# A change to a kernel

A Trainium2 kernel in Tile. Each change is traced through the code before it is run; then its result is given, and at the end why.

## The inputs

From the reference program:

~~~python
D_MODEL = 1024
BATCH = 1
SEQ = 256
DEPTH = 2
GRID_W = 64
HEAD_DIM = 64
ROPE_THETA = 10000.0
NEG_INF = -1e30
LN_EPS = 1e-5
A_HEADS = 8
A_KV_HEADS = 2
A_WINDOW = 128
A_BLOCK = 128
B_HEADS = 8
B_KH = 8
B_KW = 16
B_QW = 16
C_HEADS = 4
C_VDIM = 2 * HEAD_DIM
C_BLOCK = 128
D_WIDTH = 512
D_BLOCKS = 8
D_CONV = 4
LRU_C = 8.0
N_BRANCH = 4
BRANCH_W = 512
PEER_HEADS = 8
PEER_KEYS = 128
PEER_N = PEER_KEYS * PEER_KEYS
PEER_QDIM = 256
PEER_TOPK = 16
PEER_CHUNK = 128
ALPHA = (2.0 * DEPTH) ** 0.25
BETA = (8.0 * DEPTH) ** -0.25
A_Q = A_HEADS * HEAD_DIM
A_KV = A_KV_HEADS * HEAD_DIM
B_QKV = B_HEADS * HEAD_DIM
C_QK = C_HEADS * 2 * HEAD_DIM
C_V = C_HEADS * C_VDIM
GATE_COLS = N_BRANCH * D_MODEL
IN_SPLITS = (A_Q, A_KV, A_KV, B_QKV, B_QKV, B_QKV, C_QK, C_QK, C_V, D_WIDTH, D_WIDTH, GATE_COLS)
IN_COLS = A_Q + 2 * A_KV + 3 * B_QKV + 2 * C_QK + C_V + 2 * D_WIDTH + GATE_COLS
kernel_name = 'hybrid_gated_encoder'
~~~

The reference program's inputs, by name, type and shape:

~~~text
x: float32 [1, 256, 1024]
c: float32 [1, 1024]
w_ada: float32 [2, 1024, 6144]
b_ada: float32 [2, 6144]
w_in: float32 [2, 1024, 8960]
b_gate: float32 [2, 4096]
a_sink: float32 [2, 8]
b_rpb: float32 [2, 8, 15, 31]
c_lambda: float32 [2, 4, 64]
c_norm_g: float32 [2, 512]
d_conv_w: float32 [2, 4, 512]
d_conv_b: float32 [2, 512]
d_wa: float32 [2, 2, 8, 64, 64]
d_ba: float32 [2, 2, 512]
d_wx: float32 [2, 2, 8, 64, 64]
d_bx: float32 [2, 2, 512]
d_lam: float32 [2, 2, 512]
w_branch: float32 [2, 4, 512, 1024]
w_out: float32 [2, 1024, 1024]
ln_g: float32 [2, 2, 1024]
ln_b: float32 [2, 2, 1024]
p_wq: float32 [2, 1024, 2048]
p_subkeys: float32 [2, 8, 2, 128, 128]
p_u: float32 [2, 16384, 1024]
p_v: float32 [2, 16384, 1024]
~~~

## The kernel

This version passes the check below. Parts that the changes do not touch are left out, as marked.

~~~python
import math
from collections import deque
from contextlib import ExitStack
import numpy as np
import concourse.bass as bass
import concourse.tile as tile
from concourse import mybir
F32 = mybir.dt.float32
F32R = mybir.dt.float32r
BF = mybir.dt.bfloat16
I32 = mybir.dt.int32
U32 = mybir.dt.uint32
AF = mybir.ActivationFunctionType
OP = mybir.AluOpType
AX = mybir.AxisListType.X
DEPTH, T, D = 2, 256, 1024
NC8 = 8
ALPHA = (2.0 * DEPTH) ** 0.25
EPS = 1e-5
NEG = -1e30
P_BADA, P_BG, P_LNG, P_LNB = 0, 96, 160, 192
P_NG, P_CW, P_CB, P_BA, P_BX, P_LAM = 224, 232, 264, 272, 288, 304
NPRM = 320
C_ID, C_PERM, C_IOTA, C_COS, C_SIN, C_MA, C_MB = 0, 128, 256, 384, 640, 896, 1152
NCST = 1216
AQ, AK, AV, BQ, BK, BV, CQ, CK, CV, DX, DG, GATE = 0, 4, 5, 6, 10, 14, 18, 22, 26, 30, 34, 38
class Background:
    def __init__(self, width):
        self.active, self.pending = [None] * width, deque()
    def add(self, make):
        self.pending.append(make)
    def step(self, lane):
        if self.active[lane] is None:
            if not self.pending:
                return None
            self.active[lane] = self.pending.popleft()(lane)
        try:
            return next(self.active[lane])
        except StopIteration:
            self.active[lane] = None
            return 0.0
    def round(self):
        return any([self.step(i) is not None for i in range(len(self.active))])
    def run(self, budget):
        while budget > 0:
            c = self.step(0)
            if c is None:
                return 0.0
            budget -= c
        return -budget
class Job:
    def __init__(self, src=None, mm=None, post=None, func=None, ada=None, pre=None):
        self.src, self.mm, self.post, self.func, self.ada, self.pre = src, mm, post, func, ada, pre
        self.ready = False
def hybrid_encoder(tc, A, stop=None, dump=None):
    nc = tc.nc
    es = ExitStack()
    with es:
        es.enter_context(tc.manual_schedule())
        pp = es.enter_context(tc.tile_pool(name="persist", bufs=1))
        big = es.enter_context(tc.tile_pool(name="big", bufs=1))
        hp = es.enter_context(tc.tile_pool(name="hp", bufs=1))
        st = es.enter_context(tc.tile_pool(name="stream", bufs=2))
        wk = es.enter_context(tc.tile_pool(name="work", bufs=2))
        dr = es.enter_context(tc.tile_pool(name="dram", bufs=1, space=bass.MemoryType.DRAM))
        ps = es.enter_context(tc.tile_pool(name="psum", bufs=1, space=bass.MemoryType.PSUM))
        _body(tc, nc, A, pp, big, hp, st, wk, ps, dr, stop, dump)
def _body(tc, nc, A, pp, big, hp, st, wk, ps, dr, stop, dump):
    V, S, PE = nc.vector, nc.scalar, nc.tensor
    def bank(k, shape, dt=F32, name="bk"):
        return ps.tile(shape, dt, name=f"{name}{k}", tag=f"k{k}")
    prm = pp.tile([128, NPRM], F32, name="prm")
    nc.sync.dma_start(prm, A["prm"])
    xd = dr.tile([128, NC8, T], F32, name="xd")
    mods = [pp.tile([128, 48], F32, name=f"mods{l}") for l in range(DEPTH)]
    sink = pp.tile([128, 16], F32, name="sink")
    lam = pp.tile([128, DEPTH], F32, name="lamv")
    cst = pp.tile([128, 896], F32, name="cst")
    ident, perm, iota = (cst[:, o:o + 128] for o in (C_ID, C_PERM, C_IOTA))
    cos, sin = cst[:, C_COS:C_COS + T], cst[:, C_SIN:C_SIN + T]
    mska = pp.tile([128, 2, 128], BF, name="mska")
    mskb = pp.tile([128, 64], BF, name="mskb")
    idbf = pp.tile([128, 128], BF, name="idbf")
    ones = pp.tile([128, 1], F32, name="ones")
    sp2 = pp.tile([128, 16], F32, name="sp2")
    spn = pp.tile([128, 16], F32, name="spn")
    hba = pp.tile([128, 32], F32, name="hba")
    hbg = pp.tile([128, 64], F32, name="hbg")
    fold = pp.tile([128, 2, 2, NC8], F32, name="fold")
    opsc = pp.tile([128, NC8], F32, name="opsc")
    state = {}
    def make_cact():
        cact = wk.tile([128, D], F32, name="cact", tag="cx", bufs=1)
        nc.sync.dma_start(cact, bass.AP(tensor=A["c"].tensor, offset=A["c"].offset, ap=[[0, 128], [1, D]]))
        for k in range(4):
            x = cact[:, k * T:(k + 1) * T]
            th = wk.tile([128, T], F32, name="silu", tag="t1k", bufs=5)
            S.activation(th, x, AF.Tanh, scale=0.5)
            V.scalar_tensor_tensor(x, th, 1.0, x, op0=OP.add, op1=OP.mult)
            V.tensor_scalar(x, x, 0.5, None, op0=OP.mult)
        state["cact"] = cact
    make_cact()
    def late_setup():
        nc.sync.dma_start(cst, A["cst"][:, :896])
        tmp = big.tile([128, 320], F32, name="masks", tag="gA")
        nc.sync.dma_start(tmp, A["cst"][:, 896:])
        for t, n in ((sink, "a_sink"),):
            nc.sync.dma_start(t, bass.AP(tensor=A[n].tensor, offset=A[n].offset, ap=[[0, 128], [1, 16]]))
        V.tensor_copy(mska, tmp[:, :256].rearrange("p (a b) -> p a b", a=2))
        V.tensor_copy(mskb, tmp[:, 256:])
# ... lines 111 to 114 left out
        lt = big.tile([128, DEPTH, 2, 2, 64], F32, name="lamt", tag="gB0")
        nc.sync.dma_start(lt.rearrange("p l a b d -> p (l a b d)"),
                          bass.AP(tensor=A["c_lambda"].tensor, offset=A["c_lambda"].offset, ap=[[0, 128], [1, DEPTH * 256]]))
        d2 = big.tile([128, DEPTH * 2, 64], F32, name="lamd", tag="gB1")
        V.tensor_tensor(d2, lt.rearrange("p l a b d -> p (l a) b d")[:, :, 0], lt.rearrange("p l a b d -> p (l a) b d")[:, :, 1], op=OP.mult)
        s4 = wk.tile([128, DEPTH, 2], F32, name="lams", tag="tiny")
        V.tensor_reduce(s4.rearrange("p l a -> p (l a)"), d2, AX, OP.add)
        e4 = wk.tile([128, DEPTH, 2], F32, name="lame", tag="tiny")
        S.activation(e4, s4, AF.Exp)
        for l in range(DEPTH):
            V.tensor_tensor(lam[:, l:l + 1], e4[:, l, 0:1], e4[:, l, 1:2], op=OP.subtract)
            V.tensor_scalar(lam[:, l:l + 1], lam[:, l:l + 1], 0.8 - 0.6 * math.exp(-0.3 * l), None, op0=OP.add)
        lm = prm[:, P_LAM:P_LAM + 16]
        w = wk.tile([128, 6, 16], F32, name="sp", tag="tiny")
# ... lines 129 to 144 left out
    def drain():
        while any([b.round() for b in bgs.values()]):
            pass
    def drained(b):
        while b.round():
            pass
    def split_hi(hi, src, scale=1.0):
        S.activation(hi, src, AF.Copy, scale=scale)
    def split_lo(lo, src, hi):
        V.tensor_tensor(lo, src, hi.bitcast(F32), op=OP.subtract)
    def prod(out, whi, wlo, xhi, xlo, n, start=True, stop=True):
        for c in range(n):
            PE.matmul(out, whi(c), xhi(c), start=start and c == 0, stop=False)
            PE.matmul(out, whi(c), xlo(c), start=False, stop=False)
            PE.matmul(out, wlo(c), xhi(c), start=False, stop=stop and c == n - 1)
    def ada_job(l, n):
        def f(raw):
            V.tensor_tensor_reduce(out=raw, in0=raw, in1=state["cact"], scale=1.0,
                                   scalar=prm[:, P_BADA + 48 * l + n:P_BADA + 48 * l + n + 1],
                                   op0=OP.mult, op1=OP.add, accum_out=mods[l][:, n:n + 1])
        return Job(src=A["w_ada"][l, n], ada=f)
    def new_h():
        hi = hp.tile([128, NC8, T], F32R, name="hhi")
        lo = hp.tile([128, NC8, T], F32R, name="hlo")
        return hi, lo
    def stats(r, stp, first, last):
        sq = wk.tile([128, T], F32, name="sq", tag="t1k", bufs=5)
        S.activation(sq, r, AF.Square)
        for i, a in enumerate((r, sq)):
            for t in range(2):
                PE.matmul(stp[:, 2 * i + t:2 * i + t + 1], a[:, t * 128:(t + 1) * 128], ones,
                          start=first and i == 0 and t == 0, stop=last and i == 1 and t == 1, skip_group_check=True)
    def rsqrt(y, v, n):
        w = wk.tile([128, 3, n], F32, name="newton", tag="newton")
        V.tensor_scalar(w[:, 0].bitcast(I32), v.bitcast(I32), -0.5, float(0x5f3759df), op0=OP.mult, op1=OP.add)
        V.tensor_scalar(w[:, 1], v, 0.5, None, op0=OP.mult)
        for k in range(4):
            V.tensor_tensor(w[:, 2], w[:, 0], w[:, 0], op=OP.mult)
            V.tensor_tensor(w[:, 2], w[:, 2], w[:, 1], op=OP.mult)
            V.scalar_tensor_tensor(w[:, 0] if k < 3 else y, w[:, 2], 1.5, w[:, 0], op0=OP.subtract, op1=OP.mult)
    def bcast_col(out, col):
        PE.transpose(out, col.to_broadcast([128, 128]), ident)
    def norm(stp, r, emit):
        w = wk.tile([128, 4, 2], F32, name="lnw", tag="lnw")
        V.tensor_scalar(w[:, 0], stp[:, 0:2], 1.0 / D, None, op0=OP.mult)
        V.tensor_tensor(w[:, 1], w[:, 0], w[:, 0], op=OP.mult)
        V.scalar_tensor_tensor(w[:, 2], stp[:, 2:4], 1.0 / D, w[:, 1], op0=OP.mult, op1=OP.subtract)
        V.tensor_scalar(w[:, 2], w[:, 2], 0.0, EPS, op0=OP.max, op1=OP.add)
        rs = wk.tile([128, 2, 2], F32, name="rs", tag="rs")
        rsqrt(rs[:, 0], w[:, 2], 2)
        V.scalar_tensor_tensor(rs[:, 1], w[:, 0], -1.0, rs[:, 0], op0=OP.mult, op1=OP.mult)
        b = bank(6, [128, 2, T], name="lnb")
        for i in range(2):
            for t in range(2):
                bcast_col(b[:, i, t * 128:(t + 1) * 128], rs[:, i, t:t + 1])
        for m in range(NC8):
            t1 = wk.tile([128, T], F32, name="lnt", tag="t1k", bufs=5)
            V.tensor_tensor(t1, r[:, m], b[:, 0], op=OP.mult)
            V.tensor_tensor(t1, t1, b[:, 1], op=OP.add)
            emit(m, t1)
    def norm_to_h(stp, r, hi, lo, sc, sh, g, b):
        V.tensor_scalar(fold[:, 1, 0], g, ALPHA, None, op0=OP.mult)
        V.tensor_scalar(fold[:, 1, 1], b, ALPHA, None, op0=OP.mult)
        V.tensor_scalar(opsc, sc, 1.0, None, op0=OP.add)
# ... lines 209 to 211 left out
        def emit(m, t2):
            h = wk.tile([128, T], F32, name="hf", tag="t1k", bufs=5)
            S.activation(h, t2, AF.Identity, scale=fold[:, 0, 0, m:m + 1], bias=fold[:, 0, 1, m:m + 1])
            split_hi(hi[:, m], h)
            split_lo(lo[:, m], h, hi[:, m])
            S.activation(t2, t2, AF.Identity, scale=fold[:, 1, 0, m:m + 1], bias=fold[:, 1, 1, m:m + 1])
            S.dma_start(xd[:, m], t2)
        norm(stp, r, emit)
    jobs = []
    def start_chunk(m):
        if m == 0:
            state["h"] = new_h()
        hi, lo = state["h"]
        x = state["x"][:, m]
        V.tensor_scalar(opsc[:, m:m + 1], mods[0][:, 8 + m:9 + m], 1.0, None, op0=OP.add)
        h = wk.tile([128, T], F32, name="hf", tag="t1k", bufs=5)
        S.activation(h, x, AF.Identity, scale=opsc[:, m:m + 1], bias=mods[0][:, m:m + 1])
        split_hi(hi[:, m], h)
        split_lo(lo[:, m], h, hi[:, m])
    def start_x():
        x = big.tile([128, NC8, T], F32, name="x0", tag="gB1")
        nc.sync.dma_start(x, A["x"])
        state["x"] = x
    def start_end():
        x = state["x"]
        S.activation(x, x, AF.Copy, scale=ALPHA)
        S.dma_start(xd, x)
    def layer(l):
        pv = lambda o, w=1: prm[:, o:o + w]
        def mix_begin():
            m = big.tile([128, 64, T], F32, name="mixA", tag="gA")
            state["m"] = m
            state["bh"] = big.tile([128, 2, 16, T], F32R, name="mixB", tag="gB0")
            state["gt"] = big.tile([128, 32, T], F32, name="mixG", tag="gB1")
            state["sb"] = 0
            mf = m.rearrange("p a b -> p (a b)")
            state["wblk"] = mf[:, 55 * 256:63 * 256].rearrange("p (k j) -> p k j", k=16)
            nc.sync.dma_start(state["wblk"], A["d_w"][l])
            state["dxp"] = mf[:, 34 * 256:34 * 256 + 4 * 260].rearrange("p (c t) -> p c t", c=4)
            V.memset(state["dxp"][:, :, 0:2], 0.0)
            V.memset(state["dxp"][:, :, 258:259], 0.0)
        def sbank(shape, name):
            state["sb"] ^= 1
            return bank(3 + state["sb"], shape, name=name)
        def w_in_job(n, post):
            def mm(hi, lo):
                out = bank(state["pk"], [128, T], name="main")
                state["pk"] ^= 1
                state["out"] = out
                xh, xl = state["h"]
                prod(out, lambda c: hi[:, c], lambda c: lo[:, c], lambda c: xh[:, c], lambda c: xl[:, c], NC8)
                return out
            return Job(src=A["w_in"][l, n], mm=mm, post=post)
        def rope_post(n, slot, scale):
            def post(out):
                raw = wk.tile([128, T], F32, name="ropex", tag="t1k", bufs=5)
                S.activation(raw, out, AF.Copy, scale=scale)
                def gen(lane):
                    yield 0.0
                    rot = bank(2, [128, T], name="rot")
                    PE.matmul(rot, perm, raw, start=True, stop=True)
                    dst = state["m"][:, slot]
                    V.tensor_tensor(dst, raw, cos, op=OP.mult)
                    t2 = wk.tile([128, T], F32, name="ropet", tag="t1k", bufs=5)
                    V.tensor_tensor(t2, rot, sin, op=OP.mult)
                    V.tensor_tensor(dst, dst, t2, op=OP.add)
                bgs["small"].add(gen)
            return post
        def copy_post(slot, scale=1.0):
            def post(out):
                S.activation(state["m"][:, slot], out, AF.Copy, scale=scale)
            return post
        def v_post(dst):
            def post(out):
                raw = wk.tile([128, T], F32, name="vx", tag="t1k", bufs=5)
                S.activation(raw, out, AF.Copy)
                def gen(lane):
                    yield 0.0
                    p = bank(2, [128, 2, 128], name="vt")
                    for t in range(2):
                        PE.transpose(p[:, t], raw[:, t * 128:(t + 1) * 128], ident)
                    V.tensor_copy(dst(), p)
                bgs["small"].add(gen)
            return post
        def vdst(slot, n, k):
            def f():
                v = state["m"][:, slot:slot + n].rearrange("p a b -> p (a b)").rearrange("p (t e) -> p t e", t=2)
                return v[:, :, k * 128:(k + 1) * 128]
            return f
        def vtok(slot, n):
            return state["m"][:, slot:slot + n].rearrange("p a b -> p (a b)").rearrange("p (t e) -> p t e", t=2)
        def bsplit(src, k, scale=1.0):
            bh = state["bh"]
            split_hi(bh[:, 0, k], src)
            split_lo(bh[:, 1, k], src, bh[:, 0, k])
        def to_keys(e):
            pt = bank(5, [128, 2, T], name="pt")
            for t in range(2):
                for kc in range(2):
                    PE.transpose(pt[:, kc, t * 128:(t + 1) * 128], e[:, t, kc * 128:(kc + 1) * 128], ident)
            pts = wk.tile([128, 2, T], F32, name="pts", tag="pts", bufs=2)
            S.activation(pts, pt, AF.Copy)
            return pts
        def values(o, vsl, pts):
            for kc in range(2):
                PE.matmul(o, vsl(kc), pts[:, kc], start=kc == 0, stop=kc == 1)
        def scores(s, q, k, pb, mask):
            for t in range(2):
                PE.matmul(s[:, t], q[pb:pb + 64, t * 128:(t + 1) * 128], k[pb:pb + 64], start=True, stop=mask is None)
                if mask is not None:
                    mask(s, t)
        def mask_a(s, t):
            PE.matmul(s[:, t, 128 * (1 - t):128 * (2 - t)], idbf, mska[:, t], start=False, stop=True)
        def mask_b(s, t):
            PE.matmul(s[:, t].rearrange("p (a b) -> p a b", a=4), idbf, mskb[:, None, :].to_broadcast([128, 4, 64]), start=False, stop=True)
        def pair(lane, branch, c):
# ... lines 328 to 330 left out
            for g in range(2):
# ... lines 332 to 344 left out
                w = wk.tile([128, 5, 2], F32, name="aw", tag=f"aw{lane}", bufs=2)
                e = wk.tile([128, 2, T], F32, name="e", tag=f"e{lane}", bufs=1)
# ... lines 347 to 371 left out
        def load_bias():
            b = state["m"][:, 39:55].rearrange("p a b -> p (a b)").rearrange("p (t h k) -> p t h k", h=8, t=2)
            state["bias"] = b
            for t in range(2):
                nc.sync.dma_start(b[:, t].rearrange("p h k -> p (h k)"), A["rpb"][l, t])
        def head_c(lane, c):
            m = state["m"]
            e = []
            w = wk.tile([128, 2, 5, 2], F32, name="cw", tag="cw", bufs=2)
            for g in range(2):
# ... lines 382 to 385 left out
                e.append(wk.tile([128, 2, T], F32, name="e", tag=f"e{g}", bufs=1))
# ... lines 387 to 396 left out
            def tail(lane):
                yield 0.0
                o = bank(6 + c % 2, [128, T], name="oc")
                values(o, lambda kc: vtok(26, 4)[:, kc, 128 * c:128 * c + 128], pts)
                od = m[:, 13 + c]
                S.activation(od, o, AF.Copy)
                sq = wk.tile([128, T], F32, name="sqc", tag="t1k", bufs=5)
# ... lines 404 to 408 left out
                ms = wk.tile([128, 2, 2], F32, name="msc", tag="cms", bufs=2)
# ... lines 410 to 415 left out
                ng = wk.tile([128, 1], F32, name="ngc", tag="cng", bufs=2)
# ... lines 417 to 420 left out
        def lru(lane):
# ... lines 422 to 425 left out
            for c in range(4):
                cw = lambda k: pv(P_CW + 16 * l + 4 * k + c)
                V.tensor_scalar(xc[:, c], dxp[:, c, 0:T], cw(0), pv(P_CB + 4 * l + c), op0=OP.mult, op1=OP.add)
                for k in range(1, 4):
# ... lines 430 to 432 left out
            for d in range(2):
                for c in range(4):
# ... lines 435 to 437 left out
                    col = 8 * l + 4 * d + c
                    S.activation(tr[:, c], z[:, 0], AF.Tanh, scale=0.5, bias=hba[:, col:col + 1])
                    S.activation(ti[:, c], z[:, 1], AF.Tanh, scale=0.5, bias=hba[:, 16 + col:16 + col + 1])
                    S.activation(aa[:, c], tr[:, c], AF.Exp, scale=spn[:, col:col + 1], bias=spn[:, col:col + 1])
                    S.activation(tr[:, c], tr[:, c], AF.Tanh, scale=sp2[:, col:col + 1], bias=sp2[:, col:col + 1])
                    V.scalar_tensor_tensor(ti[:, c], ti[:, c], 1.0, xc[:, c], op0=OP.add, op1=OP.mult)
                    yield 1.4
                S.activation(tr, tr, AF.Sqrt)
                yield 1.3
                for c in range(4):
                    V.scalar_tensor_tensor(tr[:, c], aa[:, c], 1.0, tr[:, c], op0=OP.add, op1=OP.mult)
                    V.scalar_tensor_tensor(tr[:, c], tr[:, c], 0.5, ti[:, c], op0=OP.mult, op1=OP.mult)
                    dst = hf[:, c] if d == 0 else ti[:, c]
                    f = (lambda a: a) if d == 0 else (lambda a: a[:, ::-1])
                    V.tensor_tensor_scan(f(dst), f(aa[:, c]), f(tr[:, c]), 0.0, OP.mult, OP.add)
                    if d == 1:
                        V.tensor_tensor(hf[:, c], hf[:, c], ti[:, c], op=OP.add)
                    yield 1.5
            dg = m[:, 30:34]
            S.activation(dg, dg, AF.Gelu_apprx_tanh)
            yield 1.0
            for c in range(4):
                V.tensor_tensor(hf[:, c], hf[:, c], dg[:, c], op=OP.mult)
                bsplit(hf[:, c], 12 + c)
                yield 1.0
        jobs.append(Job(func=mix_begin))
        for c in range(4):
            def dxpost(out, c=c):
                S.activation(state["dxp"][:, c, 2:2 + T], out, AF.Copy)
            jobs.append(w_in_job(DX + c, dxpost))
        for c in range(4):
            jobs.append(w_in_job(DG + c, copy_post(30 + c)))
        jobs.append(Job(func=lambda: bgs["lru"].add(lru)))
        for c in range(4):
            jobs.append(w_in_job(AQ + c, rope_post(AQ + c, c, 0.125)))
        jobs.append(w_in_job(AK, rope_post(AK, 4, 1.0)))
        jobs.append(w_in_job(AV, v_post(vdst(21, 1, 0))))
        def a_ready():
            for c in range(4):
                bgs["attn"].add(lambda lane, c=c: pair(lane, 0, c))
        for c in range(4):
            jobs.append(w_in_job(BQ + c, copy_post(5 + c, 0.125)))
            if c == 1:
                jobs.append(Job(func=a_ready))
        for c in range(4):
            jobs.append(w_in_job(BK + c, copy_post(9 + c)))
        for c in range(4):
            jobs.append(w_in_job(BV + c, v_post(vdst(22, 4, c))))
        for c in range(4):
            jobs.append(w_in_job(CQ + c, rope_post(CQ + c, 13 + c, 0.125)))
            if c == 1:
                def b_ready():
                    drained(bgs["lru"])
                    load_bias()
                    for c in range(4):
                        bgs["attn"].add(lambda lane, c=c: pair(lane, 1, c))
                jobs.append(Job(func=b_ready))
        for c in range(4):
            jobs.append(w_in_job(CK + c, rope_post(CK + c, 17 + c, 1.0)))
        for c in range(4):
            jobs.append(w_in_job(CV + c, v_post(vdst(26, 4, c))))
        def gate_post(k):
            def post(out):
                S.activation(state["gt"][:, k], out, AF.Tanh, scale=0.5, bias=hbg[:, 32 * l + k:32 * l + k + 1])
            return post
        for k in range(32):
            jobs.append(w_in_job(GATE + k, gate_post(k)))
            if k == 3:
                def c_ready():
                    drained(bgs["attn"])
                    def heads(lane):
                        for c in range(4):
                            yield from head_c(lane, c)
                            yield 0.0
                    bgs["attn"].add(heads)
                jobs.append(Job(func=c_ready))
        def merge_begin():
            drain()
            state["mx"] = new_h()
            state["acc"] = None
            state["r"] = state["m"][:, 5:13]
            nc.sync.dma_start(state["r"], xd)
        jobs.append(Job(func=merge_begin))
        def branch_job(m, half):
            def mm(hi, lo):
                out = bank(state["pk"], [128, 2, T], name="main")
                state["pk"] ^= 1
                bh = state["bh"]
                for b in range(2):
                    o = 4 * (2 * half + b)
                    prod(out[:, b], lambda c: hi[:, 4 * b + c], lambda c: lo[:, 4 * b + c],
                         lambda c: bh[:, 0, o + c], lambda c: bh[:, 1, o + c], 4)
                return out
            def post(out):
                gt = state["gt"]
                t = [wk.tile([128, T], F32, name="gm", tag="t1k", bufs=5) for _ in range(2)]
                for b in range(2):
                    V.scalar_tensor_tensor(t[b], gt[:, 8 * (2 * half + b) + m], 1.0, out[:, b], op0=OP.add, op1=OP.mult)
                if half == 0:
                    acc = wk.tile([128, T], F32, name="gacc", tag="t1k", bufs=5)
                    V.tensor_tensor(acc, t[0], t[1], op=OP.add)
                    state["acc"] = acc
                else:
                    acc = state["acc"]
                    V.tensor_tensor(acc, acc, t[0], op=OP.add)
                    V.tensor_tensor(acc, acc, t[1], op=OP.add)
                    xh, xl = state["mx"]
                    split_hi(xh[:, m], acc, scale=0.5)
                    V.scalar_tensor_tensor(xl[:, m], acc, 0.5, xh[:, m].bitcast(F32), op0=OP.mult, op1=OP.subtract)
            return Job(src=A["w_br"][l, m, half], mm=mm, post=post)
        for m in range(NC8):
            for half in range(2):
                jobs.append(branch_job(m, half))
        def out_begin():
            state["st"] = bank(7, [128, 4], name="lnst")
        def out_job(m):
            def mm(hi, lo):
                out = bank(state["pk"], [128, T], name="main")
                state["pk"] ^= 1
                xh, xl = state["mx"]
                prod(out, lambda c: hi[:, c], lambda c: lo[:, c], lambda c: xh[:, c], lambda c: xl[:, c], NC8)
                return out
            def post(out):
                r = state["r"][:, m]
                V.scalar_tensor_tensor(r, out, mods[l][:, 16 + m:17 + m], r, op0=OP.mult, op1=OP.add)
                stats(r, state["st"], m == 0, m == NC8 - 1)
            return Job(src=A["w_out"][l, m], mm=mm, post=post)
        jobs.append(Job(func=out_begin))
        for m in range(NC8):
            jobs.append(out_job(m))
        def ln1():
            state["h"] = new_h()
            hi, lo = state["h"]
            norm_to_h(state["st"], state["r"], hi, lo, mods[l][:, 32:40], mods[l][:, 24:32],
                      pv(P_LNG + 16 * l, 8), pv(P_LNB + 16 * l, 8))
        jobs.append(Job(func=ln1))
        def peer_begin():
            state["GA"] = big.tile([128, 64, T], F32, name="GA", tag="gA")
            sk = big.tile([128, 16, 128], F32, name="subk", tag="gB0")
            nc.sync.dma_start(sk, A["subk"][l])
            state["sk"] = sk
            tk = big.tile([128, 8192], F32, name="topk", tag="gB1")
            o = 0
            def take(shape, dt=F32):
                nonlocal o
                n = int(np.prod(shape))
                a = tk[:, o:o + n]
                o += n
                if dt != F32:
                    a = a.bitcast(dt)
                if len(shape) == 2:
                    return a.rearrange("p (a b) -> p a b", a=shape[0])
                if len(shape) == 3:
                    return a.rearrange("p (a b c) -> p a b c", a=shape[0], b=shape[1])
                return a
# ... lines 593 to 600 left out
            ijg = wk.tile([128, 3, T], F32, name="ijg", tag="cx", bufs=1)
# ... lines 602 to 606 left out
        jobs.append(Job(func=peer_begin))
        def top16(sets):
            for val, vals, idx, rep in sets:
                V.max(vals[:, 0:8], val)
            for val, vals, idx, rep in sets:
                V.match_replace(rep, vals[:, 0:8], val, -3e38)
            for val, vals, idx, rep in sets:
                V.max(vals[:, 8:16], rep)
            for val, vals, idx, rep in sets:
                V.max_index(idx[:, 0:8], vals[:, 0:8], val)
            for val, vals, idx, rep in sets:
                V.max_index(idx[:, 8:16], vals[:, 8:16], rep)
        def scores_gen(k, q):
            def gen(lane):
                tk = state["tk"]
                yield 0.0
                sp = bank(2, [128, 2, 128], name="ssc")
                for t in range(2):
                    PE.matmul(sp[:, t], q[:, t * 128:(t + 1) * 128], state["sk"][:, k], start=True, stop=True)
                s = tk["s"][k]
                S.activation(s, sp, AF.Copy)
                def top(lane):
                    top16([(s[:, t], tk["sv"][t][:, k], tk["si"][t][:, k], tk["rep"][t]) for t in range(2)])
                    yield 2.05
                bgs["topk"].add(top)
            return gen
        def select_gen(t):
# ... lines 634 to 646 left out
            sm = wk.tile([128, 2, 8], F32, name="gsum", tag="tiny")
# ... lines 648 to 676 left out
        def slots(lo, hi):
            out = []
            for a, b, key in ((0, 64, "GA"), (64, 96, "GB0"), (96, 128, "GB1")):
                x, y = max(a, lo), min(b, hi)
                if x < y:
                    out.append(state[key][:, x - a:y - a])
            return out
        def weights_gen():
            NB = 4
            def onehots(t0):
                a = wk.tile([128, NB, 128], F32, name="oha", tag=f"e{t0 // NB % 2}", bufs=1)
                b = wk.tile([128, NB, 128], F32, name="ohb", tag="pts", bufs=2)
                for k in range(NB):
                    t = t0 + k
                    V.tensor_scalar(a[:, k], iota, state["iT"][:, t:t + 1], state["gT"][:, t:t + 1], op0=OP.is_equal, op1=OP.mult)
                    V.tensor_scalar(b[:, k], iota, state["jT"][:, t:t + 1], None, op0=OP.is_equal)
                return a, b
            state["GB0"] = big.tile([128, 32, T], F32, name="GB0", tag="gB0")
            state["GB1"] = big.tile([128, 32, T], F32, name="GB1", tag="gB1")
# ... lines 696 to 718 left out
        def topk_all(lane):
            for t in range(2):
                yield from select_gen(t)
            yield from weights_gen()
        def wq_job(k):
            def mm(hi, lo):
                out = bank(state["pk"], [128, T], name="main")
                state["pk"] ^= 1
                xh, xl = state["h"]
                prod(out, lambda c: hi[:, c], lambda c: lo[:, c], lambda c: xh[:, c], lambda c: xl[:, c], NC8)
                return out
            def post(out):
                q = wk.tile([128, T], F32, name="qf", tag="t1k", bufs=5)
                S.activation(q, out, AF.Copy)
                bgs["small"].add(scores_gen(k, q))
                if k == 15:
                    drained(bgs["small"])
                    bgs["topk"].add(topk_all)
            return Job(src=A["p_wq"][l, k], mm=mm, post=post)
        for k in range(16):
            jobs.append(wq_job(k))
        def u_job(j):
            def mm(hi, lo):
                out = bank(state["pk"], [128, T], name="main")
                state["pk"] ^= 1
                xh, xl = state["h"]
                prod(out, lambda c: hi[:, c], lambda c: lo[:, c], lambda c: xh[:, c], lambda c: xl[:, c], NC8)
                return out
            def post(out):
                while j >= 64 and state["GB0"] is None:
                    bgs["topk"].step(0)
                dst = slots(j, j + 1)[0][:, 0]
                n = state["tok"]
                if n:
                    t = wk.tile([128, T], F32, name="gel", tag="t1k", bufs=5)
                    S.activation(t[:, :n], out[:, :n], AF.Gelu_apprx_tanh)
                    if n < T:
                        S.activation(dst[:, n:], out[:, n:], AF.Gelu_apprx_tanh)
                    V.tensor_tensor(dst[:, :n], dst[:, :n], t[:, :n], op=OP.mult)
                else:
                    S.activation(dst, out, AF.Gelu_apprx_tanh)
                state["jc"] = j + 1
            return Job(src=A["p_u"][l, j], mm=mm, post=post)
        for j in range(128):
            jobs.append(u_job(j))
        def v_begin():
            drain()
            if l + 1 < DEPTH:
                make_cact()
            state["acc4"] = [bank(k, [128, 2, T], name="vacc") for k in range(4)]
            state["pk"] = 0
        jobs.append(Job(func=v_begin))
        def v_job(j):
            def pre():
                src = slots(j, j + 1)[0][:, 0]
                w2 = wk.tile([128, 2, T], F32R, name="wv", tag=f"e{j % 2}", bufs=1)
                split_hi(w2[:, 0], src)
                split_lo(w2[:, 1], src, w2[:, 0])
                state["wv", j] = w2
            def mm(hi, lo):
                w2 = state.pop(("wv", j))
                wh, wl = w2[:, 0], w2[:, 1]
                for m in range(NC8):
                    o = state["acc4"][m // 2][:, m % 2]
                    s0 = j == 0 and m % 2 == 0
                    PE.matmul(o, hi[:, m], wh, start=s0, stop=False, skip_group_check=True)
                    PE.matmul(o, hi[:, m], wl, start=False, stop=False, skip_group_check=True)
                    PE.matmul(o, lo[:, m], wh, start=False, stop=j == 127, skip_group_check=True)
                return None
            return Job(src=A["p_v"][l, j], mm=mm, pre=pre)
        def load_r():
            r = big.tile([128, NC8, T], F32, name="r2", tag="gA")
            nc.sync.dma_start(r, xd)
            state["r"] = r
        for j in range(128):
            jobs.append(v_job(j))
            if l + 1 < DEPTH and j % 2 == 1 and j // 2 < 48:
                jobs.append(ada_job(l + 1, j // 2))
            if j == 110:
                jobs.append(Job(func=load_r))
        def ln2():
            stp = bank(7, [128, 4], name="lnst")
            r = state["r"]
            for m in range(NC8):
                V.scalar_tensor_tensor(r[:, m], state["acc4"][m // 2][:, m % 2], mods[l][:, 40 + m:41 + m], r[:, m],
                                       op0=OP.mult, op1=OP.add)
                stats(r[:, m], stp, m == 0, m == NC8 - 1)
            g, b = pv(P_LNG + 16 * l + 8, 8), pv(P_LNB + 16 * l + 8, 8)
            if l + 1 < DEPTH:
                state["h"] = new_h()
                hi, lo = state["h"]
                norm_to_h(stp, r, hi, lo, mods[l + 1][:, 8:16], mods[l + 1][:, 0:8], g, b)
            else:
                def emit(m, t2):
                    o = wk.tile([128, T], F32, name="of", tag="t1k", bufs=5)
                    S.activation(o, t2, AF.Identity, scale=g[:, m:m + 1], bias=b[:, m:m + 1])
                    nc.sync.dma_start(A["out"][:, m], o)
                norm(stp, r, emit)
        jobs.append(Job(func=ln2))
    state["pk"] = 0
    jobs.append(Job(func=start_x))
    for m in range(NC8):
        jobs.append(ada_job(0, 8 + m))
        jobs.append(ada_job(0, m))
        jobs.append(Job(func=lambda m=m: start_chunk(m)))
    jobs.append(Job(func=start_end))
    jobs.append(Job(func=late_setup))
    a = len(jobs)
    for l in range(DEPTH):
        layer(l)
    rest = [16 + m for m in range(8)] + [24 + m for m in range(24)]
    out, k = jobs[:a], 0
    for i, j in enumerate(jobs[a:]):
        out.append(j)
        if j.src is not None and j.mm is not None and k < len(rest) and i % 2 == 1:
            out.append(ada_job(0, rest[k]))
            k += 1
    jobs = out
    if stop is not None:
        jobs = jobs[:stop(jobs)]
    if dump is not None:
        state["dump"] = dump
    srcs = [j for j in jobs if j.src is not None]
    nload = nsplit = 0
    NRAW, LOOK = 3, 2
    raws, splits = {}, {}
    def load(n):
        nonlocal nload
        while nload < min(n, len(srcs)):
            r = st.tile([128, NC8, 128], F32, name="raw", tag="raw", bufs=NRAW)
            nc.sync.dma_start(r.rearrange("p a b -> p (a b)"), srcs[nload].src)
            raws[nload] = r
            nload += 1
    def split_his(n):
        nonlocal nsplit
        lows = []
        while nsplit < min(n, len(srcs)):
            j = srcs[nsplit]
            load(nsplit + 1)
            r = raws.pop(nsplit)
            if j.ada:
                lows.append(lambda f=j.ada, r=r: f(r.rearrange("p a b -> p (a b)")))
            else:
                hi = st.tile([128, NC8, 128], F32R, name="whi", tag="whi", bufs=LOOK + 1)
                lo = st.tile([128, NC8, 128], F32R, name="wlo", tag="wlo", bufs=LOOK + 1)
                split_hi(hi, r)
                lows.append(lambda hi=hi, lo=lo, r=r: split_lo(lo, r, hi))
                splits[nsplit] = (hi, lo)
            nsplit += 1
        return lows
    def split_los(lows):
        for f in lows:
            f()
        load(nsplit + NRAW)
    over = 0.0
    k = 0
    last = None
    for i, j in enumerate(jobs):
        if j.func is not None:
            if last is not None:
                last()
                last = None
            j.func()
            continue
        if j.ada is not None:
            split_los(split_his(k + 1 + (LOOK if k > 16 else 0)))
            k += 1
            continue
        lows = split_his(k + 1 + LOOK)
        if j.pre is not None and not j.ready:
            j.pre()
        hi, lo = splits.pop(k)
        nxt = next(x for x in jobs[i + 1:] if x.ada is None)
        drained(bgs["small"])
        if last is not None:
            last()
            last = None
        if nxt.pre is not None:
            nxt.pre()
            nxt.ready = True
        for name in ("lru", "attn", "tail"):
            bgs[name].round()
        over = bgs["topk"].run(1.6 - over)
        split_los(lows)
        out = j.mm(hi, lo)
        if j.post is not None:
            last = lambda p=j.post, o=out: p(o)
        k += 1
    if last is not None:
        last()
    if dump is not None:
        dump(state)
def _consts():
    ident = np.eye(128, dtype=np.float32)
    perm = np.zeros((128, 128), np.float32)
    for m in range(128):
        perm[m + 32 if m % 64 < 32 else m - 32, m] = 1.0
    iota = np.broadcast_to(np.arange(128, dtype=np.float32), (128, 128))
    inv = (1.0 / (np.float32(10000.0) ** (np.arange(0, 64, 2, dtype=np.float32) / np.float32(64)))).astype(np.float32)
    ang = np.arange(T, dtype=np.float32)[:, None] * inv[None, :]
    p = np.arange(128)
    cos = np.cos(ang).astype(np.float32)[:, p % 32].T
    sin = np.sin(ang).astype(np.float32)[:, p % 32].T * np.where(p % 64 < 32, -1.0, 1.0).astype(np.float32)[:, None]
    q, k = np.arange(128)[:, None], np.arange(128)[None, :]
    ma = np.concatenate([np.where(k <= q, 0.0, NEG), np.where(k >= q, 0.0, NEG)], axis=1).astype(np.float32)
    qc, kc = q % 64, np.arange(64)[None, :]
    c0 = np.clip(qc - 8, 0, 48)
    mb = np.where((kc >= c0) & (kc < c0 + 16), 0.0, NEG).astype(np.float32)
    return np.ascontiguousarray(np.concatenate([ident, perm, iota, cos, sin, ma, mb], axis=1).astype(np.float32))
def _cols(a, n):
    return a.reshape(-1, n, 128).transpose(2, 0, 1).reshape(128, -1)
def _blocks(w):
    L, K, N = w.shape
    return np.ascontiguousarray(w.reshape(L, K // 128, 128, N // 128, 128).transpose(0, 3, 2, 1, 4)).reshape(L, N // 128, 128, K)
def layout(i):
    i = {k: np.asarray(v) for k, v in i.items()}
    heads = [c + 4 * g for c in range(4) for g in range(2)]
    o = {}
    o["x"] = np.ascontiguousarray(i["x"][0].T.reshape(8, 128, T).transpose(1, 0, 2))
    o["c"] = np.ascontiguousarray(i["c"])
    o["prm"] = np.ascontiguousarray(np.concatenate([
        _cols(i["b_ada"], 48), _cols(i["b_gate"], 32), _cols(i["ln_g"], 8), _cols(i["ln_b"], 8),
        _cols(i["c_norm_g"], 4), _cols(i["d_conv_w"], 4), _cols(i["d_conv_b"], 4),
        _cols(i["d_ba"], 4), _cols(i["d_bx"], 4), _cols(i["d_lam"], 4)], axis=1))
    o["cst"] = _consts()
    o["a_sink"] = np.ascontiguousarray(i["a_sink"])
    o["c_lambda"] = np.ascontiguousarray(i["c_lambda"])
    o["w_ada"] = np.ascontiguousarray(i["w_ada"].transpose(0, 2, 1)).reshape(DEPTH, 48, 128, D)
    w = i["w_in"]
    wa = w[:, :, :512].reshape(DEPTH, D, 8, 64)[:, :, heads].reshape(DEPTH, D, 512)
    o["w_in"] = _blocks(np.concatenate([wa, w[:, :, 512:]], axis=2))
    z = np.zeros((DEPTH, 128, 2, 2, 4, 128), np.float32)
    for k, n in enumerate(("d_wa", "d_wx")):
        b = i[n].reshape(DEPTH, 2, 4, 2, 64, 64)
        for s in range(2):
            z[:, s * 64:(s + 1) * 64, k, :, :, s * 64:(s + 1) * 64] = b[:, :, :, s].transpose(0, 3, 1, 2, 4)
    o["d_w"] = z.reshape(DEPTH, 128, 16, 128)
    r = np.pad(i["b_rpb"], ((0, 0), (0, 0), (0, 0), (48, 48)))
    r = np.stack([r[:, :, 7 - q:11 - q] for q in range(4)], axis=1)
    r = np.stack([r[..., 63 - q:127 - q] for q in range(64)], axis=2)
    o["rpb"] = np.ascontiguousarray(r).reshape(DEPTH, 2, 128, 8 * T)
    b = i["w_branch"]
    ba = b[:, :1].reshape(DEPTH, 1, 8, 64, D)[:, :, heads].reshape(DEPTH, 1, 512, D)
    b = np.concatenate([ba, b[:, 1:]], axis=1)
    b = b.reshape(DEPTH, 2, 8, 128, 8, 128).transpose(0, 4, 1, 3, 2, 5)
    o["w_br"] = np.ascontiguousarray(b).reshape(DEPTH, 8, 2, 128, D)
    o["w_out"] = _blocks(i["w_out"])
    o["p_wq"] = _blocks(i["p_wq"])
    o["subk"] = np.ascontiguousarray(i["p_subkeys"].reshape(DEPTH, 16, 128, 128).transpose(0, 3, 1, 2))
    o["p_u"] = np.ascontiguousarray(i["p_u"].reshape(DEPTH, 128, 128, 8, 128).transpose(0, 2, 4, 3, 1)).reshape(DEPTH, 128, 128, D)
    o["p_v"] = np.ascontiguousarray(i["p_v"].reshape(DEPTH, 128, 128, D).transpose(0, 2, 1, 3))
    return o
def kernel(**inputs):
    import concourse.bacc as bacc
    from concourse.bass_utils import run_bass_kernel_spmd
    arrays = layout(inputs)
    nc = bacc.Bacc("TRN2", target_bir_lowering=False, num_devices=1)
    aps = {n: nc.dram_tensor(f"in_{n}", a.shape, mybir.dt.from_np(a.dtype), kind="ExternalInput").ap() for n, a in arrays.items()}
    aps["out"] = nc.dram_tensor("out_x", (128, NC8, T), F32, kind="ExternalOutput").ap()
    with tile.TileContext(nc) as tc:
        hybrid_encoder(tc, aps)
    r = run_bass_kernel_spmd(nc, [{f"in_{n}": a for n, a in arrays.items()}], core_ids=[0])
    y = r.results[0]["out_x"]
    return np.ascontiguousarray(y.transpose(1, 0, 2).reshape(D, T).T).reshape(1, T, D)
~~~

## The check

Each version is built for the chip and then run in the instruction-level simulator with its race detector on. The run must end, and the outputs must be finite and agree with the reference within bounds. A version can fail by a data race, a semaphore race, a deadlock, NaN or inf, wrong values, a read of memory that it has not written, or a refusal by the build. The simulator fills memory that was never written with NaN and refuses most reads of bytes that still belong to an earlier tile. Tile gives a tile its slot at its first write; tiles of one tag take their slots in the order in which the code first writes them, while other ready work may be reordered; a deadlock over slots is found when the kernel is built. The race detector takes semaphore waits and drains, with what follows from them, as order. Queue order serves between TensorE's matmuls and transposes, except in the row-tile case below; on another engine it does not order a compute instruction's write after an earlier compute instruction's read, whatever the distance. It also counts as data races, when nothing orders them, two engines on one PSUM bank and 32-partition quadrant, reads included; two matmuls from different row tiles of one tiling mode into one bank and quadrant; and two Pool instructions in which different Q7 cores both read or both write the same 16 partitions, the cores being counted from each operand's start partition. A wait on an engine's compute instruction covers its earlier compute instructions. Most reads of SBUF or PSUM bytes last written under another tensor's name are refused, padding included.

## Change 1, to the kernel above

~~~diff
--- before.py
+++ after.py
@@ -24,6 +24,7 @@
 C_ID, C_PERM, C_IOTA, C_COS, C_SIN, C_MA, C_MB = 0, 128, 256, 384, 640, 896, 1152
 NCST = 1216
 AQ, AK, AV, BQ, BK, BV, CQ, CK, CV, DX, DG, GATE = 0, 4, 5, 6, 10, 14, 18, 22, 26, 30, 34, 38
+ADA = [n for m in range(8) for n in (8 + m, m)] + list(range(16, 48))
 class Background:
     def __init__(self, width):
         self.active, self.pending = [None] * width, deque()
@@ -49,9 +50,9 @@
             budget -= c
         return -budget
 class Job:
-    def __init__(self, src=None, mm=None, post=None, func=None, ada=None, pre=None):
-        self.src, self.mm, self.post, self.func, self.ada, self.pre = src, mm, post, func, ada, pre
-        self.ready = False
+    def __init__(self, src=None, mm=None, post=None, func=None, pre=None):
+        self.src, self.mm, self.post, self.func, self.pre = src, mm, post, func, pre
+        self.ready, self.hooks = False, []
 def hybrid_encoder(tc, A, stop=None, dump=None):
     nc = tc.nc
     es = ExitStack()
@@ -157,15 +158,17 @@
             PE.matmul(out, whi(c), xhi(c), start=start and c == 0, stop=False)
             PE.matmul(out, whi(c), xlo(c), start=False, stop=False)
             PE.matmul(out, wlo(c), xhi(c), start=False, stop=stop and c == n - 1)
-    def ada_job(l, n):
-        def f(raw):
-            V.tensor_tensor_reduce(out=raw, in0=raw, in1=state["cact"], scale=1.0,
+    def ada_load(l, i, buf):
+        nc.sync.dma_start(buf.rearrange("p a b -> p (a b)"), A["w_ada"][l, i])
+    def ada_sum(l, i, buf):
+        for k in range(2):
+            n = ADA[2 * i + k]
+            V.tensor_tensor_reduce(out=buf[:, k], in0=buf[:, k], in1=state["cact"], scale=1.0,
                                    scalar=prm[:, P_BADA + 48 * l + n:P_BADA + 48 * l + n + 1],
                                    op0=OP.mult, op1=OP.add, accum_out=mods[l][:, n:n + 1])
-        return Job(src=A["w_ada"][l, n], ada=f)
     def new_h():
-        hi = hp.tile([128, NC8, T], F32R, name="hhi")
-        lo = hp.tile([128, NC8, T], F32R, name="hlo")
+        hi = hp.tile([128, NC8, T], F32R, name="hhi", tag="hhi")
+        lo = hp.tile([128, NC8, T], F32R, name="hlo", tag="hlo")
         return hi, lo
     def stats(r, stp, first, last):
         sq = wk.tile([128, T], F32, name="sq", tag="t1k", bufs=5)
@@ -219,6 +222,7 @@
         norm(stp, r, emit)
     jobs = []
     def start_chunk(m):
+        ada_sum(0, m, state["ada"][:, m])
         if m == 0:
             state["h"] = new_h()
         hi, lo = state["h"]
@@ -229,9 +233,12 @@
         split_hi(hi[:, m], h)
         split_lo(lo[:, m], h, hi[:, m])
     def start_x():
-        x = big.tile([128, NC8, T], F32, name="x0", tag="gB1")
+        x = big.tile([128, NC8, T], F32, name="x0", tag="gB0")
         nc.sync.dma_start(x, A["x"])
         state["x"] = x
+        state["ada"] = big.tile([128, 8, 2, D], F32, name="ada0", tag="gA")
+        for m in range(NC8):
+            ada_load(0, m, state["ada"][:, m])
     def start_end():
         x = state["x"]
         S.activation(x, x, AF.Copy, scale=ALPHA)
@@ -242,7 +249,6 @@
             m = big.tile([128, 64, T], F32, name="mixA", tag="gA")
             state["m"] = m
             state["bh"] = big.tile([128, 2, 16, T], F32R, name="mixB", tag="gB0")
-            state["gt"] = big.tile([128, 32, T], F32, name="mixG", tag="gB1")
             state["sb"] = 0
             mf = m.rearrange("p a b -> p (a b)")
             state["wblk"] = mf[:, 55 * 256:63 * 256].rearrange("p (k j) -> p k j", k=16)
@@ -461,6 +467,7 @@
                 bsplit(hf[:, c], 12 + c)
                 yield 1.0
         jobs.append(Job(func=mix_begin))
+        first = len(jobs)
         for c in range(4):
             def dxpost(out, c=c):
                 S.activation(state["dxp"][:, c, 2:2 + T], out, AF.Copy)
@@ -500,6 +507,18 @@
             def post(out):
                 S.activation(state["gt"][:, k], out, AF.Tanh, scale=0.5, bias=hbg[:, 32 * l + k:32 * l + k + 1])
             return post
+        if l == 0:
+            def stage(i):
+                if i == 0:
+                    state["ada"] = big.tile([128, 4, 2, D], F32, name="ada1", tag="gB1")
+                ada_load(0, 8 + i, state["ada"][:, i % 4])
+            w = [j for j in jobs[first:] if j.src is not None]
+            for i in range(12):
+                w[3 * i].hooks.append(lambda i=i: stage(i))
+                w[3 * i + 2].hooks.append(lambda i=i: ada_sum(0, 8 + i, state["ada"][:, i % 4]))
+        def gates_begin():
+            state["gt"] = big.tile([128, 32, T], F32, name="mixG", tag="gB1")
+        jobs.append(Job(func=gates_begin))
         for k in range(32):
             jobs.append(w_in_job(GATE + k, gate_post(k)))
             if k == 3:
@@ -790,10 +809,18 @@
             r = big.tile([128, NC8, T], F32, name="r2", tag="gA")
             nc.sync.dma_start(r, xd)
             state["r"] = r
+        todo = [(0, 20 + i) for i in range(4)] + [(1, i) for i in range(24)] if l == 0 else []
         for j in range(128):
             jobs.append(v_job(j))
-            if l + 1 < DEPTH and j % 2 == 1 and j // 2 < 48:
-                jobs.append(ada_job(l + 1, j // 2))
+            i, k = divmod(j, 4)
+            if i < len(todo):
+                if k == 0:
+                    def vstage(i):
+                        state["ada", i % 2] = hp.tile([128, 2, D], F32, name="adav", tag=("hhi", "hlo")[i % 2])
+                        ada_load(*todo[i], state["ada", i % 2])
+                    jobs[-1].hooks.append(lambda i=i: vstage(i))
+                elif k == 3:
+                    jobs[-1].hooks.append(lambda i=i: ada_sum(*todo[i], state["ada", i % 2]))
             if j == 110:
                 jobs.append(Job(func=load_r))
         def ln2():
@@ -818,22 +845,11 @@
     state["pk"] = 0
     jobs.append(Job(func=start_x))
     for m in range(NC8):
-        jobs.append(ada_job(0, 8 + m))
-        jobs.append(ada_job(0, m))
         jobs.append(Job(func=lambda m=m: start_chunk(m)))
     jobs.append(Job(func=start_end))
     jobs.append(Job(func=late_setup))
-    a = len(jobs)
     for l in range(DEPTH):
         layer(l)
-    rest = [16 + m for m in range(8)] + [24 + m for m in range(24)]
-    out, k = jobs[:a], 0
-    for i, j in enumerate(jobs[a:]):
-        out.append(j)
-        if j.src is not None and j.mm is not None and k < len(rest) and i % 2 == 1:
-            out.append(ada_job(0, rest[k]))
-            k += 1
-    jobs = out
     if stop is not None:
         jobs = jobs[:stop(jobs)]
     if dump is not None:
@@ -856,14 +872,11 @@
             j = srcs[nsplit]
             load(nsplit + 1)
             r = raws.pop(nsplit)
-            if j.ada:
-                lows.append(lambda f=j.ada, r=r: f(r.rearrange("p a b -> p (a b)")))
-            else:
-                hi = st.tile([128, NC8, 128], F32R, name="whi", tag="whi", bufs=LOOK + 1)
-                lo = st.tile([128, NC8, 128], F32R, name="wlo", tag="wlo", bufs=LOOK + 1)
-                split_hi(hi, r)
-                lows.append(lambda hi=hi, lo=lo, r=r: split_lo(lo, r, hi))
-                splits[nsplit] = (hi, lo)
+            hi = st.tile([128, NC8, 128], F32R, name="whi", tag="whi", bufs=LOOK + 1)
+            lo = st.tile([128, NC8, 128], F32R, name="wlo", tag="wlo", bufs=LOOK + 1)
+            split_hi(hi, r)
+            lows.append(lambda hi=hi, lo=lo, r=r: split_lo(lo, r, hi))
+            splits[nsplit] = (hi, lo)
             nsplit += 1
         return lows
     def split_los(lows):
@@ -880,15 +893,11 @@
                 last = None
             j.func()
             continue
-        if j.ada is not None:
-            split_los(split_his(k + 1 + (LOOK if k > 16 else 0)))
-            k += 1
-            continue
         lows = split_his(k + 1 + LOOK)
         if j.pre is not None and not j.ready:
             j.pre()
         hi, lo = splits.pop(k)
-        nxt = next(x for x in jobs[i + 1:] if x.ada is None)
+        nxt = jobs[i + 1]
         drained(bgs["small"])
         if last is not None:
             last()
@@ -896,6 +905,8 @@
         if nxt.pre is not None:
             nxt.pre()
             nxt.ready = True
+        for f in j.hooks:
+            f()
         for name in ("lru", "attn", "tail"):
             bgs[name].round()
         over = bgs["topk"].run(1.6 - over)
@@ -943,7 +954,8 @@
     o["cst"] = _consts()
     o["a_sink"] = np.ascontiguousarray(i["a_sink"])
     o["c_lambda"] = np.ascontiguousarray(i["c_lambda"])
-    o["w_ada"] = np.ascontiguousarray(i["w_ada"].transpose(0, 2, 1)).reshape(DEPTH, 48, 128, D)
+    a = i["w_ada"].transpose(0, 2, 1).reshape(DEPTH, 48, 128, D)[:, ADA].reshape(DEPTH, 24, 2, 128, D)
+    o["w_ada"] = np.ascontiguousarray(a.transpose(0, 1, 3, 2, 4)).reshape(DEPTH, 24, 128, 2 * D)
     w = i["w_in"]
     wa = w[:, :, :512].reshape(DEPTH, D, 8, 64)[:, :, heads].reshape(DEPTH, D, 512)
     o["w_in"] = _blocks(np.concatenate([wa, w[:, :, 512:]], axis=2))
~~~

### Trace

1. The hunks in order.
- `ADA` is a new module list of 48 column numbers.
- `Job` loses `ada` and gains `hooks`.
- `ada_job` becomes `ada_load` (sync DMA) and `ada_sum` (two VectorE reductions into `mods`).
- `new_h` gets explicit tags `hhi` and `hlo` in pool `hp`.
- `start_chunk` calls `ada_sum(0, m, ...)`. `start_x` moves `x0` from gB1 to gB0 and adds `ada0` in gA with eight loads.
- `mix_begin` drops `mixG`, and a new `gates_begin` makes it in gB1.
- Layer 0 gets hooks on the w_in jobs, through `ada1` in gB1.
- The v jobs get hooks through `adav` in tags hhi and hlo.
- The old interleaving of ada jobs and the ada branches of the driver go. `nxt = jobs[i + 1]`, and hooks run before `bgs` rounds.
- `layout` permutes and pairs `w_ada`.

2. Columns and layout. `ADA` is 8,0,9,1,...,15,7,16,...,47. For i=0 the pair is (8,0), for i=7 (15,7), for i=8 (16,17), for i=23 (46,47). The host array `[:, ADA].reshape(DEPTH, 24, 2, 128, D)` transposed by (0,1,3,2,4) puts, in partition p of block i, row p of column block ADA[2i] and then of ADA[2i+1]. `ada_sum` reads `buf[:, k]` with `n = ADA[2 * i + k]` and adds into `mods[l][:, n:n + 1]` with bias column `P_BADA + 48 * l + n`. The pairing agrees on both sides.

3. Shapes. `ada_load` writes [128, 2048] fp32 from `w_ada[l, i]`, which is [128, 2 * D]. `buf[:, k]` is [128, 1024], like `cact`. VectorE has all operands in SBUF, all starting at partition 0, so the two-quadrant hang in the Trainium skill's Vector page does not arise. `out` equals `in0` exactly, so there is no shifted overlap.

4. Slot sizes. `ada0` is 8*2*1024*4 = 65536 bytes; `mixA` is 64*256*4 = 65536. `ada1` is 4*2*1024*4 = 32768; `mixG` is 32*256*4 = 32768. `adav` is 2*1024*4 = 8192; `hhi` is 8*256*4 = 8192. `x0` at 8192 sits inside gB0, where `mixB` takes 32768. No tag grows.

5. Start. Does each column exist before it is read? `start_x` issues x and eight loads; `start_chunk(m)` first sums 8+m and m, then reads `mods[0][:, 8 + m:9 + m]` and `mods[0][:, m:m + 1]`. For m=0 columns 8 and 0, for m=7 columns 15 and 7. `cact` was built by `make_cact()` earlier. Tile tracks the DMA to VectorE dependency.

6. Tag order at the start. gA: `ada0`, `masks`, `mixA`. The last `ada0` reader is `start_chunk(7)`, issued before `late_setup` writes `masks`. gB0: `x0`, `lamt`, `mixB`. The last reader of `x0` is `S.dma_start(xd, x)` in `start_end`, ahead of `late_setup`. gB1: `lamd`, `ada1`, `mixG`. Every older tile has all its accessors issued before the next first write, so the slot waits point backwards. Some of `late_setup` is left out; its printed tiles are consistent.

7. Layer 0 hooks. Are there enough jobs in `w`? DX 4, DG 4, AQ 4, AK, AV, BQ 4, BK 4, BV 4, CQ 4, CK 4, CV 4 make 38. The last index is 3*11+2 = 35, so it fits; func jobs are filtered by `j.src is not None`. Trip i=0: w[0] makes `ada1` and loads block 8 into quarter 0; w[2] sums 16 and 17. Trip i=4: w[12] reloads quarter 0, after the sum at w[2]; Tile sees the WAR. Trip i=11: w[33] loads block 19 into quarter 3; w[35] sums 38 and 39. `gates_begin` comes after w[37], so `mixG`'s first write in `gate_post(0)` follows every `ada1` access.

8. Does anything need `mixG` earlier? The printed users are `gate_post` and `branch_job`, both later. For layer 1 `mixG` follows layer 0's `GB1`, whose last reads in the v jobs are long issued.

9. Is `cact` alive in these hooks? Its tag `cx` is taken again by `ijg` in `peer_begin`, after w_in. Then `v_begin` calls `make_cact()` after `drain()` for l=0, so the v hooks use the new `state["cact"]`. `ada_sum` looks the key up when it runs.

10. V hooks. `todo` has 4+24 = 28 entries; i = j//4 reaches 27 at j = 108..111. `jobs[-1]` is the v job just appended. j=0: `vstage(0)` allocates in hhi; the last hhi readers are the u matmuls through `state["h"]`, all issued before `v_begin`. j=3 sums (0,20). j=4 loads into hlo, j=7 sums. j=8 allocates hhi again, after the j=3 sum. Last: j=108 loads into hlo (27%2=1), j=111 sums (1,23), columns 46 and 47. `ln2` calls `new_h` after j=127. `state["ada", i % 2]` is overwritten only at 4(i+2), after 4i+3, so each lambda finds its own tile; the tuple key differs from `state["ada"]`.

11. Does the mix of F32 and F32R in a tag let a matmul read unrounded data? The next `hhi` after `adav` is a new tile written fully by `split_hi` in `norm_to_h` for m 0..7 before use; part of that function is left out, but these lines are printed.

12. Consumers of the columns. `out_job` l=0 reads 16..23, summed at w[2]..w[11]. `ln1` reads 24..39, the last summed at w[35]. `ln2` l=0 reads 40..47, summed at j=3..15, and `mods[1]` 0..15, summed by j=47. Layer 1 reads the rest after that. None is read unwritten.

13. Driver. Can `nxt = jobs[i + 1]` run past the end? The last job is `ln2`, a func, so each source job has a successor. After j=110 the next is `load_r`, whose `pre` is None, and job 111 runs its own `pre`. `srcs` and `k` now count only mm jobs, in step with `splits.pop(k)`. First trip k=0: `split_his(3)` loads and splits 0..2 into three whi slots; the lows free the raws, then `load(6)` fills 3..5. k=1 splits 3, whose slot needs mm 0, already issued. Order holds.

14. Could the sync queue block on itself? The DMAs there wait for VectorE, ScalarE or TensorE work issued earlier in program order. `vstage(0)` waits for u matmuls whose raw loads precede it. No cycle appears.

15. Scope. `i`, `k`, `w` and `first` are locals of `layer`; the printed nested functions bind their own or take parameters, and the hook lambdas bind `i=i`. `lru` and `pair` are partly left out; the printed lines use none of these freely.

16. Weighing. No fault was found. The riskiest new access is the `adav` DMA into `hhi` while u matmuls may still read it; the tile release of `state["h"]`, with all readers issued before `v_begin`, closes it. The forecast is a pass.

Verdict before the run: it passes the check (chance of passing: 90 in 100).

### Result

The version passed the check.

## Why change 1 passed

A near version deadlocked:

~~~text
DeadlockException: Deadlock detected!
Tile masks_185 (needed by I-186, InstDMACopy from kernel.py::107) is waiting for a slot of tag 'gA' of pool 'big' (bufs=1); all of that tag's slots are held by ada0_115.
If the tiles on a line above must be live at the same time, raise bufs= for their tag or give some of them another tag.
  line 990, in kernel: with tile.TileContext(nc) as tc:
~~~

From that version to this one:

~~~diff
--- before.py
+++ after.py
@@ -816,8 +816,8 @@
             if i < len(todo):
                 if k == 0:
-                    def stage(i):
+                    def vstage(i):
                         state["ada", i % 2] = hp.tile([128, 2, D], F32, name="adav", tag=("hhi", "hlo")[i % 2])
                         ada_load(*todo[i], state["ada", i % 2])
-                    jobs[-1].hooks.append(lambda i=i: stage(i))
+                    jobs[-1].hooks.append(lambda i=i: vstage(i))
                 elif k == 3:
                     jobs[-1].hooks.append(lambda i=i: ada_sum(*todo[i], state["ada", i % 2]))
~~~

Each hook looks up its function only when the driver runs it, after `layer` has finished. The first hooks run `lambda i=i: stage(i)`. `i` is frozen by the default argument, but `stage` is a local of `layer` and is read late. That is Python's closure rule, so the deciding rule comes from the code.

In the near version the loop over v jobs also defined `def stage(i)`. In layer 0 that rebinds the same local, so the hooks on `w` would have called the v-phase function. `ada1` would never be made and `state["ada"]` would stay `ada0`. The sums `ada_sum(0, 8 + i, state["ada"][:, i % 4])` would then read `ada0` during the w_in jobs, from `w[2]` to `w[35]`, long after `late_setup` writes `masks`.

Both tiles use tag gA of a one-slot pool. `masks` needs the slot before those reads, and the slot is freed only after them. The message names exactly this: `masks_185` waits for gA, held by `ada0_115`.

With `vstage`, `stage` keeps its first meaning. `w[0]` replaces `state["ada"]` by `ada1` in gB1, and the last reader of `ada0` is `start_chunk(7)`, ahead of `late_setup`.

On a chip. No chip run of this version is shown, and a pass in the simulator leaves that open.

The trace in hindsight. The forecast was right. Steps 6 and 7 decided it: `ada0` ends at `start_chunk(7)`, and 38 jobs cover the last index 35. Step 7 took it for granted that the hook's `stage` is the function beside it.

Step 15 came nearest to the risk. It listed `i`, `k`, `w` and `first` and checked that `i` is bound, but did not check which function the late-read names `stage` and `vstage` reach.

Steps 6, 11 and 15 touched left-out lines of `late_setup`, `norm_to_h`, `lru` and `pair`. The pass settles the slot order and the absence of a deadlock for this build.

To carry over. When a change puts closures on a list to run later, check every name they read late, function names included, for a second definition in the same enclosing function; binding the loop index does not protect the function name.
